# A change to a kernel

A Trainium2 kernel in raw Bass. Each change is traced through the code before it is run; then its result is given, and at the end why.

## The inputs

From the reference program:

~~~python
D_MODEL = 1024
BATCH = 1
SEQ = 256
DEPTH = 2
NORM_EPS = 1e-6
D_FF = 2816
FFN_RES_SCALE = 0.5
CONV_K = 4
SSD_HEADS = 16
SSD_HEAD_DIM = 64
SSD_WIDTH = SSD_HEADS * SSD_HEAD_DIM
SSD_GROUPS = 2
SSD_STATE = 128
SSD_CHUNK = 128
SSD_XBC = SSD_WIDTH + 2 * SSD_GROUPS * SSD_STATE
LRU_WIDTH = 1024
LRU_BLOCKS = 16
LRU_BLOCK_DIM = LRU_WIDTH // LRU_BLOCKS
LRU_C = 8.0
HYB_IN = SSD_WIDTH + SSD_XBC + SSD_HEADS + LRU_WIDTH + LRU_WIDTH
HYB_SPLITS = (SSD_WIDTH,
              SSD_WIDTH + SSD_XBC,
              SSD_WIDTH + SSD_XBC + SSD_HEADS,
              SSD_WIDTH + SSD_XBC + SSD_HEADS + LRU_WIDTH)
HYB_OUT = SSD_WIDTH + LRU_WIDTH
DIFF_HEADS = 8
DIFF_HEAD_DIM = 64
DIFF_WIDTH = DIFF_HEADS * 2 * DIFF_HEAD_DIM
Q_BLOCK = 128
ROPE_THETA = 500000.0
ROT_DIM = DIFF_HEAD_DIM // 4
N_EVEN = (DEPTH + 1) // 2
N_ODD = DEPTH // 2
kernel_name = "hybrid_ssd_rglru_diffattn_macaron"
~~~

The reference program's inputs, by name, type and shape:

~~~text
x: float32 [1, 256, 1024]
norm_ff1: float32 [2, 1024]
ffn1_gate: float32 [2, 1024, 2816]
ffn1_up: float32 [2, 1024, 2816]
ffn1_down: float32 [2, 2816, 1024]
norm_mix: float32 [2, 1024]
norm_ff2: float32 [2, 1024]
ffn2_gate: float32 [2, 1024, 2816]
ffn2_up: float32 [2, 1024, 2816]
ffn2_down: float32 [2, 2816, 1024]
hyb_w_in: float32 [1, 1024, 4624]
ssd_conv_w: float32 [1, 4, 1536]
ssd_conv_b: float32 [1, 1536]
ssd_dt_bias: float32 [1, 16]
ssd_a_log: float32 [1, 16]
ssd_d: float32 [1, 16]
ssd_norm: float32 [1, 1024]
lru_conv_w: float32 [1, 4, 1024]
lru_conv_b: float32 [1, 1024]
lru_w_ra: float32 [1, 16, 64, 64]
lru_b_ra: float32 [1, 1024]
lru_w_ix: float32 [1, 16, 64, 64]
lru_b_ix: float32 [1, 1024]
lru_lambda: float32 [1, 1024]
hyb_w_out: float32 [1, 2048, 1024]
dif_w_qkv: float32 [1, 1024, 3072]
dif_lq1: float32 [1, 64]
dif_lk1: float32 [1, 64]
dif_lq2: float32 [1, 64]
dif_lk2: float32 [1, 64]
dif_subln: float32 [1, 128]
dif_w_o: float32 [1, 1024, 1024]
final_norm: float32 [1024]
~~~

## The kernel

This version passes the check below. Parts that the changes do not touch are left out, as marked.

~~~python
import math
from contextlib import ExitStack
import numpy as np
import concourse.bass as bass
from concourse import mybir
P = 128
D, T, FF = 1024, 256, 2816
DT, FT = D // P, FF // P
TC = T // P
F32, F32R, BF16 = mybir.dt.float32, mybir.dt.float32r, mybir.dt.bfloat16
# ... lines 11 to 18 stand in the diff
XBC, LW = 1536, 1024
NX, NL = XBC // P, LW // P
HEADS, HD = 16, 64
AH = 8
COL_Z, COL_XBC, COL_DT = 0, 1024, 2560
COL_GATE, COL_XB = 2576, 3600
LAMBDA_INIT = 0.8 - 0.6 * math.exp(-0.3 * 1)
MASKED = -3.0e38
SQRT_UP = 2.0 ** 40
PHASES = [("ffn", 0), ("hyb", 0), ("ffn", 1), ("ffn", 2), ("att", 0), ("ffn", 3)]
PAIRS = {"ffn": FT + DT, "hyb": 18 + DT, "att": 12 + DT // 2}
# ... lines 30 to 40 left out
NCON = _at
# ... lines 42 to 48 left out
def trunk(nc, a, out, phases=PHASES):
    ctx = ExitStack()
    with ctx:
        def sb(name, shape, dt=F32):
            return ctx.enter_context(nc.sbuf_tensor(name, shape, dt))
        def sem(name):
            return ctx.enter_context(nc.semaphore(name))
        raw = sb("raw", [P, RING, SLOT])
        whi = sb("whi", [P, RING, SLOT], F32R)
        wlo = sb("wlo", [P, RING, SLOT], F32R)
        h = sb("h", [P, DT, T])
        xn = sb("xn", [P, DT, 2, T], F32R)
        hid = sb("hid", [P, FT, 2, T], F32R)
# ... lines 62 to 66 left out
        con = sb("con", [P, NCON])
        eps = sb("eps", [P, 1])
        arena = sb("arena", [P, 16272])
# ... lines 70 to 72 left out
        psum = ctx.enter_context(nc.psum_tensor("psum", [P, 8, 512], F32))
        banks = [psum[:, i, :] for i in range(8)]
        scores_ps = psum[:, 5:7, :]
        def cst(name):
            lo_, hi_ = CON[name]
            return con[:, lo_:hi_]
        ones = cst("ones")
        s_vec = sem("s_vec")
        s_ones = sem("s_ones")
        s_const = sem("s_const")
# ... lines 83 to 89 stand in the diff
        s_whi = sem("s_whi")
        s_wlo = sem("s_wlo")
        s_blk = sem("s_blk")
        s_h = sem("s_h")
        s_hr = sem("s_hr")
        s_xhi = sem("s_xhi")
        s_xlo = sem("s_xlo")
        s_sq = sem("s_sq")
# ... lines 98 to 111 left out
        s_gu = sem("s_gu")
        s_cor = sem("s_cor")
# ... lines 114 to 123 left out
            first.append(first[-1] + PAIRS[kind])
        def hidden_before(n):
            return FT * sum(1 for kind, _ in phases[:n] if kind == "ffn")
        gu = arena[:, 0:1024].rearrange("p (b g t) -> p b g t", b=2, g=2)
        act_g = arena[:, 1024:1536].rearrange("p (b t) -> p b t", b=2)
        hu = arena[:, 1536:2048].rearrange("p (b t) -> p b t", b=2)
        cor = arena[:, 2048:3072].rearrange("p (b g t) -> p b g t", b=2, g=2)
        fin = arena[:, 4096:4096 + DT * T].rearrange("p (d t) -> p d t", d=DT)
# ... lines 132 to 174 stand in the diff
            dve.tensor_tensor(wlo[:, s, 0:k * P], raw[:, s, 0:k * P], whi[:, s, 0:k * P].bitcast(F32),
                              ALU.subtract).then_inc(s_wlo, 1)
        def multiply(pe, b, s, k, x, k0, acc, start=True, stop=True, need=None, part=None):
            hi, lo = tile_of(whi, s, k), tile_of(wlo, s, k)
            pe.wait_ge(s_whi, b + 1)
            for j in part or range(k):
                t = k0 + j
                if need:
                    need(t)
                pe.matmul(acc, hi[:, j, :], x[:, t, 0, :], start=start and j == 0, stop=False)
                pe.matmul(acc, hi[:, j, :], x[:, t, 1, :], start=False, stop=False)
            pe.wait_ge(s_wlo, b + 1)
            for j in part or range(k):
                mm = pe.matmul(acc, lo[:, j, :], x[:, k0 + j, 0, :], start=False, stop=stop and j == k - 1)
            if j == k - 1:
                mm.then_inc(s_blk, 1)
        def multiply_wide(pe, b, s, k, x, k0, acc, start=True, stop=True, need=None, part=None, rounded_done=None,
                          rest=None):
            hi, lo = tile_of(whi, s, k), tile_of(wlo, s, k)
            pe.wait_ge(s_whi, b + 1)
            own = rest is not None
            rest = rest if own else acc[:, T:2 * T]
            for j in part or range(k):
                t = k0 + j
                if need:
                    need(t)
                mm = pe.matmul(acc, hi[:, j, :], x[:, t, :, :], start=start and j == 0,
                               stop=own and stop and j == k - 1)
            if rounded_done is not None:
                mm.then_inc(rounded_done, 1)
            pe.wait_ge(s_wlo, b + 1)
            for j in part or range(k):
                mm = pe.matmul(rest, lo[:, j, :], x[:, k0 + j, 0, :], start=own and start and j == 0,
                               stop=stop and j == k - 1)
            if j == k - 1:
                mm.then_inc(s_blk, 1)
        def early_tiles(n):
            late = 2 if n and phases[n - 1][0] == "att" else 1
            return range(0, DT - late), range(DT - late, DT)
        def wide(g, m):
            return banks[(2 + m, m)[g]]
        def rest_of(g):
            return banks[5 + g][:, 0:T]
# ... lines 218 to 223 stand in the diff
            return banks[pair % 2][:, :].rearrange("p (g t) -> p g t", g=2)
        def convert_hi(act, pair, k):
            for b in (2 * pair, 2 * pair + 1):
                split_hi(act, b, b % RING, k, b // RING)
# ... lines 228 to 236 stand in the diff
        def plain(split):
            split()
        def read_out(eng, pair):
            if pair < 0:
                return
            n = max(m for m in range(len(phases)) if first[m] <= pair)
            kind, j = phases[n][0], pair - first[n]
            inner = {"ffn": FT, "hyb": 18, "att": 12}[kind]
            if j >= inner:
                eng.wait_ge(s_h, DT * n + {"ffn": j - inner + 1, "hyb": j - inner - 1, "att": 2 * (j - inner + 1)}[kind])
            elif kind == "ffn":
                eng.wait_ge(s_gu, hidden_before(n) + j + 1)
            elif kind == "hyb":
                eng.wait_ge(s_pr, j + 1)
            elif j < AH:
# ... lines 252 to 254 left out
        def fresh(eng, n, d):
            if n == 0:
                eng.wait_ge(s_x[max(i for i, (k0, _) in enumerate(PARTS) if k0 <= d)], 16)
            else:
                eng.wait_ge(s_h, DT * (n - 1) + d + 1)
        def residual_hi(act, n, d):
            fresh(act, n, d)
            w = norm_weight(phases, n) + d
            if n == len(phases):
                act.activation(fin[:, d, :], h[:, d, :], ACT.Copy, scale=vec[:, w:w + 1]).then_inc(s_fw, 1)
                return
            act.activation(xn[:, d, 0, :], h[:, d, :], ACT.Copy, scale=vec[:, w:w + 1]).then_inc(s_xhi, 1)
            scalar_square(act, n, d)
        def residual_lo(dve, n, d):
# ... lines 269 to 272 left out
            dve.wait_ge(s_xhi, DT * n + d + 1)
            w = norm_weight(phases, n) + d
            dve.scalar_tensor_tensor(xn[:, d, 1, :], h[:, d, :], vec[:, w:w + 1],
                                     xn[:, d, 0, :].bitcast(F32), ALU.mult, ALU.subtract).then_inc(s_xlo, 1)
            vector_sum(dve, n, d)
        xsq = arena[:, 4096:4096 + DT * T].rearrange("p (d t) -> p d t", d=DT)
        def input_squares(act, d):
            act.activation(xsq[:, d:d + 2, :], h[:, d:d + 2, :], ACT.Square).then_inc(s_xsq, 1)
        def input_sums(dve, step):
            if step < 3:
                dve.wait_ge(s_xsq, step + 2)
                if step:
                    dve.wait_ge(s_xadd, step)
                dve.tensor_tensor(xsq[:, 0:2, :], xsq[:, 0:2, :], xsq[:, 2 * step + 2:2 * step + 4, :],
                                  ALU.add).then_inc(s_xadd, 1)
            else:
                dve.wait_ge(s_xadd, 3)
                dve.tensor_tensor(sumsq[:], xsq[:, 0, :], xsq[:, 1, :], ALU.add).then_inc(s_xadd, 1)
# ... lines 291 to 296 left out
        def residual_square(pool, n, d):
# ... lines 298 to 309 left out
            pool.tensor_tensor(sumsq[:], sumsq[:], sq[:], ALU.add).then_inc(s_acc, 1)
# ... lines 311 to 321 left out
        def vector_sum(dve, n, d):
# ... lines 323 to 326 left out
            dve.tensor_tensor(sumsq[:], sumsq[:], sq_slot(d), ALU.add).then_inc(s_acc, 1)
# ... lines 328 to 330 left out
        def token_sums(pe, n):
            if n:
                pe.wait_ge(s_acc, DT * (squares_before(n) + 1))
                pe.wait_ge(s_rms, n)
                if n == 1:
                    pe.wait_ge(s_const, 32)
            else:
                pe.wait_ge(s_xadd, 4)
                pe.wait_ge(s_ones, 16)
            pe.matmul(sums_bank(n), ones, sumsq[:], start=True, stop=True).then_inc(s_stat, 1)
# ... lines 341 to 345 left out
        def last_sums(pe):
# ... lines 347 to 351 left out
            for c in range(TC):
                mm = pe.matmul(banks[4 + c][:, 0:1], sq[:, c * P:(c + 1) * P], ones[:, 0:1], start=False, stop=True)
            mm.then_inc(s_lsum, 1)
        def last_root(act):
            act.wait_ge(s_lsum, 1)
            act.activation(last_rms, psum[:, 4:4 + TC, 0:1].rearrange("p c t -> p (c t)"), ACT.Sqrt, scale=1.0 / D,
                           bias=eps[:, 0:1]).then_inc(s_lrms, 1)
        def last_spread(pe):
            pe.wait_ge(s_lrb, 1)
            for c in range(TC):
                mm = pe.matmul(banks[6][:, c * P:(c + 1) * P], last_scale[:, c:c + 1].to_broadcast([P, P]), cst("ident"),
                               start=True, stop=True)
            mm.then_inc(s_lbc, 1)
# ... lines 365 to 371 left out
        def reciprocal_of_rows(dve, src, dst, turned, few, semaphore):
            base = turns[0]
            turns[0] += 2
            dve.transpose(turned, src).then_inc(s_turn, 1)
# ... lines 376 to 378 left out
            dve.transpose(blocks_of_32(dst), few.unsqueeze(2).to_broadcast([P, few.shape[1], 32])).then_inc(semaphore, 1)
# ... lines 380 to 382 left out
            reciprocal_of_rows(dve, rms[:], rb[:], rb[:], small[:, 150:158], s_rb)
            dve.wait_ge(s_rb, n + 1)
        def add_residual(dve, n, d, acc, scale):
            dve.wait_ge(s_acc, DT * squares_before(n) + d + 1)
            dve.scalar_tensor_tensor(h[:, d, :], acc, scale, h[:, d, :], ALU.mult, ALU.add).then_inc(s_h, 1)
        def ffn_matrices(i):
            pre = "ffn1" if i % 2 == 0 else "ffn2"
            return [a[f"{pre}_{m}"][i // 2] for m in ("gate", "up", "down")]
# ... lines 391 to 413 stand in the diff
                    load(sp, it * RING + (b0 + 2 * FT + s), s,
# ... lines 415 to 427 stand in the diff
                                  need=need, rounded_done=s_dhi if m else None, rest=rest_of(g))
# ... lines 429 to 467 stand in the diff
            read_out(pe, p1 - 2)
            down(p1, 0, lambda t: pe.wait_ge(s_hlo, hb + t + 1))
            down(p1 + 1, 1)
            with pe.Fori(1, DT // 2) as it:
                for g in range(2):
                    pe.wait_ge(s_h, it * 2 + (DT * n + g - 1))
# ... lines 474 to 482 stand in the diff
            def hidden_hi(q, g, j):
                act.wait_ge(s_hu, q + 1)
                act.activation(hid[:, bass.ds(j, 1), 0, :].rearrange("p a t -> p (a t)"), hu[:, g, :],
                               ACT.Copy).then_inc(s_hhi, 1)
            if n == 0:
                for i, (k0, k1) in enumerate(PARTS):
# ... lines 489 to 521 stand in the diff
                if e < 2:
                    corrections(p0 + FT - 2 + e, e)
                    silu(hb + FT - 2 + e, e)
                    hidden_hi(hb + FT - 2 + e, e, FT - 2 + e)
                else:
                    if n + 1 == len(phases) and e == 2:
                        act.activation(small[:, 4:5], eps[:, 0:1], ACT.Sqrt).then_inc(s_table, 1)
                    residual_hi(act, n + 1, e - 2)
                convert_hi(act, p0 + FT + e, KD)
                if n + 1 < len(phases) and phases[n + 1][0] == "hyb":
                    if e == 3:
                        lambda_exp_of_lru(act)
                    elif e == 4:
                        lambda_ln_of_lru(act)
            def left(d):
                def work(split):
                    residual_hi(act, n + 1, d)
                    split()
                return work
# ... lines 541 to 552 stand in the diff
            def product(q, g):
                dve.wait_ge(s_gn, q + 1)
                dve.wait_ge(s_silu, q + 1)
                dve.tensor_tensor(hu[:, g, :], act_g[:, g, :], gu[:, g, 1, :], ALU.mult).then_inc(s_hu, 1)
            def hidden_lo(q, g, j):
# ... lines 558 to 567 stand in the diff
                hidden_lo(q, g, it * 2 + (g - 2))
            if n == 0:
                for i, (k0, k1) in enumerate(PARTS):
# ... lines 571 to 599 stand in the diff
                if e < 2:
                    q = hb + FT - 2 + e
                    merge(p0 + FT - 2 + e, q, e)
                    normalize(q, e)
                    product(q, e)
                    hidden_lo(q, e, FT - 2 + e)
                else:
                    down_out(dve, n, e - 2)
                convert_lo(dve, p0 + FT + e, KD)
                if n + 1 < len(phases) and phases[n + 1][0] == "hyb":
                    if e == 2:
                        lambda_args(dve)
                    elif e == 4:
                        lambda_u(dve)
                    elif e == 5:
                        lambda_value_of_lru(dve)
            def left(d):
                def work(split):
                    down_out(dve, n, d)
                    split()
                return work
            return [left(DT - 2), left(DT - 1), plain, plain]
        def down_out(dve, n, d):
            p = first[n] + FT + d
            at = hidden_before(n) // FT * DT + d
# ... lines 625 to 627 left out
            acc = wide(0, d % 2)
            dve.scalar_tensor_tensor(h[:, d, :], acc[:, 0:T], 0.5, h[:, d, :], ALU.mult, ALU.add).then_inc(s_hr, 1)
            dve.wait_ge(s_hr, 2 * at + 1)
            dve.scalar_tensor_tensor(h[:, d, :], acc[:, T:2 * T], 0.5, h[:, d, :], ALU.mult, ALU.add).then_inc(s_hr, 1)
            dve.wait_ge(s_blk, 2 * p + 2)
            dve.wait_ge(s_hr, 2 * at + 2)
            dve.scalar_tensor_tensor(h[:, d, :], rest_of(d % 2), 0.5, h[:, d, :], ALU.mult, ALU.add).then_inc(s_h, 1)
# ... lines 635 to 751 left out
        XT_BANK = (4, 2, 7, 7)
# ... lines 753 to 779 left out
        def lambda_u(dve):
            dve.wait_ge(s_lme, 2)
            dve.tensor_scalar(lt[2], lt[1], 1.0, None, ALU.add).then_inc(s_lmu, 1)
# ... lines 783 to 797 left out
        def hyb_weights(pool):
            pool.memset(arena[:, 7168:9216], 0.0).then_inc(s_zero, 1)
# ... lines 800 to 830 left out
        def hyb_tensor(pe, n, i):
            p0 = first[n]
            def dt_product():
                pe.wait_ge(s_wdt, 1)
                for k in range(DT):
                    mm = pe.matmul(banks[3][0:2 * HEADS, :], wdt_parts[:, k, :], xn[:, k, :, :],
                                   start=k == 0, stop=k == DT - 1)
                mm.then_inc(s_dtp, 1)
# ... lines 839 to 842 left out
            def dt_to_tokens():
                pe.wait_ge(s_dtx, 1)
                pe.wait_ge(s_sel, 1)
                for c in range(TC):
                    for g in range(2):
                        mm = pe.matmul(dt_tok[:, c * HEADS:(c + 1) * HEADS], dt_parts[:, g, c * P:(c + 1) * P], part_sum,
                                       start=g == 0, stop=g == 1)
                mm.then_inc(s_dtt, 1)
# ... lines 851 to 857 left out
            def c_dot_b():
                pe.wait_ge(s_xc, 4)
                pe.wait_ge(s_rms, n + 1)
                for g in range(2):
                    bm, cm, out_ = xbc[:, 8 + g, :], xbc[:, 10 + g, :], cb_ps[:, g, :]
                    pe.matmul(out_[:, 0:T], bm[:, 0:P], cm, start=True, stop=True)
                    mm = pe.matmul(out_[:, T:T + P], bm[:, P:T], cm[:, P:T], start=True, stop=True)
                mm.then_inc(s_cbp, 1)
            def x_to_tokens(g):
# ... lines 867 to 872 left out
                for c in range(TC):
                    for m in range(2):
                        mm = pe.transpose(banks[XT_BANK[g]][:, (2 * c + m) * P:(2 * c + m + 1) * P],
                                          xbc[:, 2 * g + m, c * P:(c + 1) * P], ident)
                mm.then_inc(s_xtp, 1)
# ... lines 878 to 905 left out
            def group_sums():
                pe.wait_ge(s_gs, 2 * NL)
                for t in range(NL):
# ... lines 909 to 911 left out
                    mm = pe.matmul(banks[3 + g][:, 0:T], ones, sz[:, t, :], start=t % 4 == 0, stop=t % 4 == 3)
                    if t % 4 == 3:
                        mm.then_inc(s_ysum, 1)
# ... lines 915 to 928 left out
            for j in range(18):
                read_out(pe, p0 + j - 2)
                for m in range(2):
                    b = 2 * (p0 + j) + m
                    for part in early_tiles(n) if j + m == 0 else (None,):
                        multiply(pe, b, b % RING, DT, xn, 0, half(p0 + j, m),
                                 need=(lambda t: pe.wait_ge(s_xlo, DT * n + t + 1)) if j + m == 0 else None, part=part)
# ... lines 936 to 943 left out
            def out_block(k, part=None):
# ... lines 945 to 948 left out
                multiply(pe, b, b % RING, DT, hid, 8 * q, out_sum(d), start=q == 0, stop=q == 1,
                         need=ready if d == 0 else None, part=part)
# ... lines 951 to 960 left out
        def hyb_scalar(act, n, i, before):
# ... lines 962 to 984 left out
            def take_sums():
                act.wait_ge(s_sums, 1)
                act.activation(cs, sum_rows, ACT.Copy).then_inc(s_cs, 1)
                act.activation(tok[:, 2 * HEADS:], sum_tok, ACT.Copy).then_inc(s_tok, 1)
# ... lines 989 to 992 left out
            def take_cb_off():
                act.wait_ge(s_cbp, 1)
                act.activation(cbm[:, :, P:T], cb_ps[:, :, P:T], ACT.Copy).then_inc(s_cbo, 1)
# ... lines 996 to 1049 left out
            def lru_hi(k):
                act.wait_ge(s_yb, k + 1)
                for m in range(2):
                    act.activation(hid[:, 8 + 2 * k + m, 0, :], gate_of(k)[:, m, :], ACT.Copy).then_inc(s_bhi, 1)
# ... lines 1054 to 1060 left out
            def y_hi(t):
                act.wait_ge(s_yn, t + 1)
                act.activation(hid[:, t, 0, :], xbc[:, t, :], ACT.Copy).then_inc(s_yhi, 1)
# ... lines 1064 to 1100 left out
            def left(d):
                def work(split):
                    split()
                    residual_hi(act, n + 1, d)
                return work
# ... lines 1106 to 1114 left out
        def hyb_vector(dve, n, i, before):
            p0 = first[n]
            link = chain(dve, s_sp)
            def scaled(j, dst):
                dve.wait_ge(s_blk, 2 * (p0 + j) + 2)
                dve.tensor_tensor(dst, both(p0 + j), rb2, ALU.mult).then_inc(s_pr, 1)
            def conv_taps(j):
                for k in (2, 1, 0):
                    for m in range(2):
                        o, name, step, c = conv_tile(2 * j + m)
# ... lines 1125 to 1134 left out
            def dt_weights():
                dve.wait_ge(s_hw, 80)
                dve.wait_ge(s_blk, 2 * p0)
                top, rest = (wdt_parts[:, :, HEADS * g:HEADS * g + HEADS] for g in range(2))
# ... lines 1139 to 1172 left out
            def take_cb():
                dve.wait_ge(s_cbp, 1)
                dve.wait_ge(s_cbo, 1)
                blocks = cb_ps[:, :, 0:3 * P].rearrange("p g (c t) -> p g c t", c=3)[:, :, 0:3:2, :]
                dst = cbm.rearrange("p g (c t) -> p g c t", c=3)[:, :, 0:3:2, :]
                dve.tensor_tensor(dst, blocks, tri.unsqueeze(1).unsqueeze(1).to_broadcast([P, 2, 2, P]),
                                  ALU.mult).then_inc(s_cb, 1)
            def take_x(g):
                dve.wait_ge(s_xtp, g + 1)
                src = banks[XT_BANK[g]][:, :].rearrange("p (c q e) -> p c q e", c=TC, q=4)
# ... lines 1183 to 1324 left out
            def left(d):
                def work(split):
                    dve.wait_ge(s_blk, 2 * (p0 + 18) + OUT_BLOCKS.index((d, 1)) + 1)
                    add_residual(dve, n, d, out_sum(d), 1.0)
                    split()
                    residual_lo(dve, n + 1, d)
                return work
            def last(split):
                for d in (DT - 2, DT - 1):
                    dve.wait_ge(s_blk, 2 * (p0 + 18) + OUT_BLOCKS.index((d, 1)) + 1)
# ... lines 1335 to 1391 left out
        on, squares = (places[x].rearrange("p (b k e) -> p b k e", b=2, k=4) for x in ("on", "squares"))
        oss, orms, orb = (small[:, 42 + 8 * k:50 + 8 * k].rearrange("p (b k) -> p b k", b=2) for k in range(3))
        O_BANK, OT_BANK = (2, 5, 6, 2), (4, 4, 3, 5)
        VW = 4 * P
# ... lines 1396 to 1408 left out
        def turn(sp, t):
# ... lines 1410 to 1417 left out
        def att_sync(sp, n, i):
# ... lines 1419 to 1426 left out
            for g in range(2):
                for q in range(4):
                    if q % 2 == 0:
                        turn(sp, 4 + 2 * g + q // 2)
                    sp.wait_ge(s_wlo, b - RING + 1)
                    sp.dma_start(v_tile(raw, b), w[2 * P * q:2 * P * q + 2 * P, 2 * D + VW * g:2 * D + VW * g + VW]
                                 .rearrange("(k p) m -> p k m", p=P)).then_inc(s_raw[b % RING], 16)
# ... lines 1434 to 1437 left out
        def att_tensor(pe, n, i):
# ... lines 1439 to 1442 left out
            def scale_to_tokens():
                pe.wait_ge(s_lame, 1)
                pe.wait_ge(s_rb, n + 1)
                for c in range(TC):
                    mm = pe.matmul(banks[3][:, 2 + c:3 + c], rb[:, c * P:(c + 1) * P], ident[:, 0:1], start=True,
                                   stop=True)
                mm.then_inc(s_rbt, 1)
            def scores(t):
# ... lines 1451 to 1457 left out
                for rows, cols, at_, to in ((0, P, 0, P), (P, T, P, W3)):
                    for c in range(2):
                        q, k = (qr[64 * c:64 * c + 64, t % 2, g, :] for g in range(2))
                        mm = pe.matmul(banks[5 + c][:, at_:to], q[:, rows:rows + P], k[:, 0:cols], start=False,
                                       stop=to == W3)
                mm.then_inc(s_sc, 1)
            def weights_turned(t):
# ... lines 1465 to 1467 left out
                for k in range(3):
                    mm = pe.transpose(banks[7][:, k * P:k * P + P], aa[:, t % 2, k * P:k * P + P], ident)
                mm.then_inc(s_tr, 1)
            def outputs(i):
# ... lines 1472 to 1479 left out
                for m in range(2):
# ... lines 1481 to 1485 left out
                    mm = pe.matmul(o[:, P:T], ats[:, t, T:W3], v1, start=False, stop=True)
                mm.then_inc(s_o, 1)
            def outputs_turned(i):
# ... lines 1489 to 1493 left out
                for k in range(4):
                    mm = pe.transpose(banks[OT_BANK[i]][:, k * P:(k + 1) * P], on[:, i % 2, k, :], ident)
                mm.then_inc(s_ot, 1)
# ... lines 1497 to 1503 left out
            for j in range(AH):
                read_out(pe, p0 + j - 2)
                for m in range(2):
                    b = 2 * (p0 + j) + m
                    for part in early_tiles(n) if j + m == 0 else (None,):
                        multiply(pe, b, b % RING, DT, xn, 0, half(p0 + j, m),
                                 need=(lambda t: pe.wait_ge(s_xlo, DT * n + t + 1)) if j + m == 0 else None, part=part)
# ... lines 1511 to 1514 left out
            def v_block(g, q):
# ... lines 1516 to 1520 left out
                hi, lo = v_tile(whi, b), v_tile(wlo, b)
                pe.wait_ge(s_whi, b + 1)
# ... lines 1523 to 1527 left out
                pe.wait_ge(s_wlo, b + 1)
                for c in range(TC):
                    for k in range(2):
                        mm = pe.matmul(v_bank(n, g, c)[:, 0:VW], xn[:, 2 * q + k, 0, c * P:(c + 1) * P], lo[:, k, :],
                                       start=False, stop=q == 3 and k == 1)
                mm.then_inc(s_blk, 1)
# ... lines 1534 to 1552 left out
            def out_block(k, part=None):
# ... lines 1554 to 1561 left out
                multiply(pe, b, b % RING, DT, hid, 0, out_acc(n, k),
                         need=(lambda t: pe.wait_ge(s_olo, t // 2 + 1)) if k == 0 else None, part=part)
# ... lines 1564 to 1579 left out
        def att_scalar(act, n, i, before):
# ... lines 1581 to 1591 left out
            def take_weights(t):
                act.wait_ge(s_tr, t + 1)
                act.activation(ats[:, t, :], banks[7][:, 0:W3], ACT.Copy).then_inc(s_ats, 1)
            def take_scale():
                act.wait_ge(s_rbt, 1)
                act.activation(rtok, banks[3][:, 2:2 + TC], ACT.Copy).then_inc(s_rtok, 1)
            def take_qk(t):
                act.wait_ge(s_blk, 2 * (p0 + t) + 2)
# ... lines 1600 to 1602 left out
                act.activation(qk[:, t % 2, :, :], both(p0 + t), ACT.Copy).then_inc(s_qraw, 1)
            def take_v(g):
                act.wait_ge(s_blk, 2 * (p0 + AH) + 4 * g + 4)
# ... lines 1606 to 1622 left out
            def output_hi(i):
                act.wait_ge(s_ot, i + 1)
                act.activation(hid[:, 2 * i:2 * i + 2, 0, :], banks[OT_BANK[i]][:, :].rearrange("p (m t) -> p m t", m=2),
                               ACT.Copy, scale=wsub).then_inc(s_ohi, 1)
# ... lines 1627 to 1664 left out
            def left(e):
                def work(split):
                    for m in range(2):
                        residual_hi(act, n + 1, 2 * e + m)
                    split()
                return work
            return [left(2), plain, left(3), plain]
        def att_vector(dve, n, i, before):
# ... lines 1673 to 1680 left out
            def lambda_value():
                dve.wait_ge(s_lame, 1)
                dve.tensor_tensor(lam, lexp[:, 0:1], lexp[:, 1:2], ALU.subtract).then_inc(s_lam, 1)
                dve.wait_ge(s_lam, 2)
                dve.tensor_scalar(lam, lam, LAMBDA_INIT, None, ALU.add).then_inc(s_lam, 1)
# ... lines 1686 to 1692 left out
            def rope(t):
# ... lines 1694 to 1703 left out
                dve.tensor_tensor(qr[:, t % 2, :, :], t1, t2, ALU.add).then_inc(s_qr, 1)
# ... lines 1705 to 1711 left out
            def head_weights(t):
# ... lines 1713 to 1722 left out
                for qb, (lo, hi) in enumerate(QB):
                    link(dve.tensor_scalar(tmp[:, lo:hi], pr[:, b, 1, lo:hi], rc[:, b, 2 * qb + 1:2 * qb + 2], lam,
                                           ALU.mult, ALU.mult))
                    link(dve.scalar_tensor_tensor(aa[:, b, lo:hi], pr[:, b, 0, lo:hi], rc[:, b, 2 * qb:2 * qb + 1],
                                                  tmp[:, lo:hi], ALU.mult, ALU.subtract))
# ... lines 1728 to 1735 left out
            def output_lo(i):
                dve.wait_ge(s_ohi, i + 1)
                dve.scalar_tensor_tensor(hid[:, 2 * i:2 * i + 2, 1, :],
                                         banks[OT_BANK[i]][:, :].rearrange("p (m t) -> p m t", m=2), wsub,
                                         hid[:, 2 * i:2 * i + 2, 0, :].bitcast(F32), ALU.mult,
                                         ALU.subtract).then_inc(s_olo, 1)
            def split_out(k):
                b = 2 * (p0 + 12) + k
                split_lo(dve, b, b % RING, DT)
# ... lines 1745 to 1753 left out
            begin_lo(dve, p0, DT, before)
# ... lines 1755 to 1774 left out
            def out_pair(e, between=lambda: None):
                p = p0 + 12 + e
                dve.wait_ge(s_blk, 2 * p + 2)
# ... lines 1778 to 1784 left out
            def left(e):
                def work(split):
                    out_pair(e)
                    split()
                return work
            return [left(2), left(3), plain, plain]
# ... lines 1791 to 1795 left out
        def _(sp):
            for n, (kind, i) in enumerate(phases):
                {"ffn": ffn_sync, "hyb": hyb_sync, "att": att_sync}[kind](sp, n, i)
            for i, (d0, d1) in enumerate(OUTS):
# ... lines 1800 to 1803 left out
        def _(pe):
            pe.wait_ge(s_warm, 1)
            for i in range(WARM):
                pe.matmul(banks[7][:, 0:T], rb[:, 0:P], rb[:], start=True, stop=True)
            for n, (kind, i) in enumerate(phases):
                {"ffn": ffn_tensor, "hyb": hyb_tensor, "att": att_tensor}[kind](pe, n, i)
            last_sums(pe)
            last_spread(pe)
        @block.scalar
        def _(act):
# ... lines 1814 to 1819 stand in the diff
                before = {"ffn": ffn_scalar, "hyb": hyb_scalar, "att": att_scalar}[kind](act, n, i, before)
            nothing = lambda: None
            for left in before[:2]:
                left(nothing)
            last_square(act)
            for left in before[2:]:
                left(nothing)
            last_root(act)
        @block.vector
        def _(dve):
# ... lines 1830 to 1832 left out
            before = []
            for n, (kind, i) in enumerate(phases):
                before = {"ffn": ffn_vector, "hyb": hyb_vector, "att": att_vector}[kind](dve, n, i, before)
            for left in before:
                left(lambda: None)
# ... lines 1838 to 1845 left out
        def _(pool):
            for n in range(len(phases) + 1):
                for d in range(DT) if n else ():
                    residual_square(pool, n, d)
                if n == 0:
                    pool.wait_ge(s_gu, 4)
# ... lines 1852 to 1859 left out
def tables():
    con = np.zeros((P, NCON), np.float32)
    def put(name, v):
        con[:, CON[name][0]:CON[name][1]] = v
# ... lines 1864 to 1872 left out
    for c in range(P // hd):
        for r in range(half):
            lo, hi = c * hd + r, c * hd + half + r
            cos[lo] = cos[hi] = np.cos(ang[:, r])
            sin[lo] = sin[hi] = np.sin(ang[:, r])
            sin[lo] = -sin[lo]
    put("cos", cos)
    put("sin", sin)
    return con
def kernel(**inputs):
# ... lines 1883 to 1891 left out
    arrays = {
# ... lines 1893 to 1896 left out
        "con": tables(),
# ... lines 1898 to 1907 left out
~~~

## The check

Each version is built for the chip and then run in the instruction-level simulator with its race detector on. The run must end, and the outputs must be finite and agree with the reference within bounds. A version can fail by a data race, a semaphore race, a deadlock, NaN or inf, wrong values, a read of memory that it has not written, or a refusal by the build. The simulator fills memory that was never written with NaN and refuses most reads of bytes that still belong to an earlier tile. The race detector takes semaphore waits and drains, with what follows from them, as order. Queue order serves between TensorE's matmuls and transposes, except in the row-tile case below; on another engine it does not order a compute instruction's write after an earlier compute instruction's read, whatever the distance. It also counts as data races, when nothing orders them, two engines on one PSUM bank and 32-partition quadrant, reads included; two matmuls from different row tiles of one tiling mode into one bank and quadrant; and two Pool instructions in which different Q7 cores both read or both write the same 16 partitions, the cores being counted from each operand's start partition. A wait on an engine's compute instruction covers its earlier compute instructions. Most reads of SBUF or PSUM bytes last written under another tensor's name are refused, padding included.

## Change 1, to the kernel above

~~~diff
--- before.py
+++ after.py
@@ -11,8 +11,9 @@
 ALU, ACT, AX = mybir.AluOpType, mybir.ActivationFunctionType, mybir.AxisListType.X
 EPS = 1e-6
 RING = 4
-WARM = 5
-PARTS = ((0, 2), (2, 4), (4, 6), (6, 7), (7, 8))
+WARM = 4
+PARTS = ((0, 1), (1, 2), (2, 4), (4, 6), (6, 8))
+STAGED = 9216
 KD = FT // 2
 SLOT = KD * P
 SLOT_IN = DT * P
@@ -83,7 +84,8 @@
         s_x = [sem(f"s_x{i}") for i in range(len(PARTS))]
         s_eps = sem("s_eps")
         s_raw = [sem(f"s_raw{i}") for i in range(RING)]
-        s_part = [sem(f"s_part{i}") for i in range(len(PARTS) - 1)]
+        s_staged = [sem(f"s_staged{i}") for i in range(RING)]
+        s_part = [sem(f"s_part{i}") for i in range(len(PARTS))]
         s_dhi = sem("s_dhi")
         s_phi = sem("s_phi")
         s_plo = sem("s_plo")
@@ -132,43 +134,58 @@
         rb2 = rb[:].unsqueeze(1).to_broadcast([P, 2, T])
         def tile_of(buf, s, k):
             return buf[:, s, 0:k * P].rearrange("p (k m) -> p k m", k=k)
-        def load(sp, b, s, src, k, ring_full=True):
-            if ring_full and not (isinstance(b, int) and b < RING):
+        def load(sp, b, s, src, k):
+            if isinstance(b, int) and b < 3 * RING:
+                sp.wait_ge(s_wlo, RING)
+            else:
                 sp.wait_ge(s_wlo, b - RING + 1)
             sp.dma_start(tile_of(raw, s, k), src).then_inc(s_raw[s], 16)
         LAST = len(PARTS) - 1
+        X_BY_SYNC = 2
         OUTS = ((0, 1), (1, 2), (2, 4), (4, 6), (6, 8))
         def part_of(buf, i):
             k0, k1 = PARTS[i]
-            return buf[:, 0:2, k0 * P:k1 * P]
+            return buf[:, 0:RING, k0 * P:k1 * P]
         def load_part(sp, i, gate, up):
             k0, k1 = PARTS[i]
-            for s, w in enumerate((gate, up)):
-                sp.dma_start(tile_of(raw, s, DT)[:, k0:k1, :], w[k0 * P:k1 * P, 0:P]
-                             .rearrange("(k p) m -> p k m", p=P)).then_inc(s_part[i] if i < LAST else s_raw[s], 16)
+            for k in range(k0, k1):
+                for s, w in enumerate((gate, up)):
+                    dst = raw[:, s:RING:2, k * P:(k + 1) * P]
+                    src = w[k * P:(k + 1) * P, 0:2 * P].rearrange("p (b m) -> p b m", b=2)
+                    sp.dma_start(dst, src).then_inc(s_part[i], 16)
         def part_hi(act, i):
+            act.wait_ge(s_part[i], 32 * (PARTS[i][1] - PARTS[i][0]))
             if i < LAST:
-                act.wait_ge(s_part[i], 32)
                 act.activation(part_of(whi, i), part_of(raw, i), ACT.Copy).then_inc(s_phi, 1)
             else:
-                act.wait_ge(s_raw[0], 16)
-                act.wait_ge(s_raw[1], 16)
-                act.activation(part_of(whi, i), part_of(raw, i), ACT.Copy).then_inc(s_whi, 2)
+                act.activation(part_of(whi, i), part_of(raw, i), ACT.Copy).then_inc(s_whi, RING)
         def part_lo(dve, i):
             src, top = part_of(raw, i), part_of(whi, i).bitcast(F32)
             if i < LAST:
                 dve.wait_ge(s_phi, i + 1)
                 dve.tensor_tensor(part_of(wlo, i), src, top, ALU.subtract).then_inc(s_plo, 1)
             else:
-                dve.wait_ge(s_whi, 2)
-                dve.tensor_tensor(part_of(wlo, i), src, top, ALU.subtract).then_inc(s_wlo, 2)
+                dve.wait_ge(s_whi, RING)
+                dve.tensor_tensor(part_of(wlo, i), src, top, ALU.subtract).then_inc(s_wlo, RING)
+        def staged(s):
+            return arena[:, STAGED + s * SLOT_IN:STAGED + (s + 1) * SLOT_IN]
+        def load_staged(sp, s, w, c):
+            sp.dma_start(staged(s).rearrange("p (k m) -> p k m", k=DT),
+                         w[:, c:c + P].rearrange("(k p) m -> p k m", p=P)).then_inc(s_staged[s], 16)
+        def staged_hi(act, s):
+            act.wait_ge(s_blk, s + 1)
+            act.wait_ge(s_staged[s], 16)
+            act.activation(whi[:, s, 0:SLOT_IN], staged(s), ACT.Copy).then_inc(s_whi, 1)
+        def staged_lo(dve, s):
+            dve.wait_ge(s_whi, RING + s + 1)
+            dve.tensor_tensor(wlo[:, s, 0:SLOT_IN], staged(s), whi[:, s, 0:SLOT_IN].bitcast(F32),
+                              ALU.subtract).then_inc(s_wlo, 1)
         def load_x(sp, i, k0, k1):
             tiles = slice(k0, k1)
             sp.dma_start(h[:, tiles, :], a["xT"].rearrange("(d p) t -> p d t", p=P)[:, tiles, :]).then_inc(s_x[i], 16)
-        def split_hi(act, b, s, k, turn, ring_full=True):
-            if ring_full and not (isinstance(b, int) and b < RING):
-                act.wait_ge(s_blk, b - RING + 1)
-            act.wait_ge(s_raw[s], turn * 16 + 16)
+        def split_hi(act, b, s, k, turn):
+            act.wait_ge(s_blk, b - RING + 1)
+            act.wait_ge(s_raw[s], turn * 16 - 16)
             act.activation(whi[:, s, 0:k * P], raw[:, s, 0:k * P], ACT.Copy).then_inc(s_whi, 1)
         def split_lo(dve, b, s, k):
             dve.wait_ge(s_whi, b + 1)
@@ -218,6 +235,9 @@
         def wide_parts(g):
             pair = psum[:, 2:4, :] if g == 0 else psum[:, 0:2, :]
             return pair[:, :, 0:T], pair[:, :, T:2 * T]
+        def third_parts(g):
+            pair = psum[:, 6:8, :]
+            return pair[:, :, 0:T], pair[:, :, T:2 * T]
         def half(pair, m):
             return banks[pair % 2][:, m * T:(m + 1) * T]
         def both(pair):
@@ -228,9 +248,9 @@
         def convert_lo(dve, pair, k):
             for b in (2 * pair, 2 * pair + 1):
                 split_lo(dve, b, b % RING, k)
-        def begin_hi(act, p0, k, before, ring_full=True):
+        def begin_hi(act, p0, k, before):
             for b, left in zip(range(2 * p0, 2 * p0 + RING), before):
-                left(lambda: split_hi(act, b, b % RING, k, b // RING, ring_full))
+                left(lambda: split_hi(act, b, b % RING, k, b // RING))
         def begin_lo(dve, p0, k, before):
             for b, left in zip(range(2 * p0, 2 * p0 + RING), before):
                 left(lambda: split_lo(dve, b, b % RING, k))
@@ -391,23 +411,25 @@
         def ffn_sync(sp, n, i):
             gate, up, down = ffn_matrices(i)
             b0 = 2 * first[n]
-            def gate_up(it, ring_full):
+            def gate_up(it):
                 for s in range(RING):
                     c = it * (2 * P) + (s // 2) * P
                     load(sp, it * RING + (b0 + s), s,
-                         (gate, up)[s % 2][:, bass.ds(c, P)].rearrange("(k p) m -> p k m", p=P), DT, ring_full)
+                         (gate, up)[s % 2][:, bass.ds(c, P)].rearrange("(k p) m -> p k m", p=P), DT)
             if n == 0:
                 for i, (k0, k1) in enumerate(PARTS):
-                    load_x(sp, i, k0, k1)
+                    if i < X_BY_SYNC:
+                        load_x(sp, i, k0, k1)
                     load_part(sp, i, gate, up)
-                for s, w in ((2, gate), (3, up)):
-                    load(sp, s, s, w[:, P:2 * P].rearrange("(k p) m -> p k m", p=P), DT)
-                sp.dma_start(con[:, 0:P], a["con"][:, 0:P]).then_inc(s_ones, 16)
-                gate_up(1, True)
+                for s in range(RING):
+                    load_staged(sp, s, (gate, up)[s % 2], 2 * P + (s // 2) * P)
+                    if s == 1:
+                        sp.dma_start(con[:, 0:P], a["con"][:, 0:P]).then_inc(s_ones, 16)
+                gate_up(2)
                 sp.dma_start(con[:, P:NCON], a["con"][:, P:NCON]).then_inc(s_const, 16)
                 sp.dma_start(heads[:], a["heads"]).then_inc(s_const, 16)
-            with sp.Fori(2 if n == 0 else 0, FT // 2) as it:
-                gate_up(it, True)
+            with sp.Fori(3 if n == 0 else 0, FT // 2) as it:
+                gate_up(it)
             with sp.Fori(0, DT // 2) as it:
                 for s in range(RING):
                     rows = down[(s % 2) * KD * P:(s % 2 + 1) * KD * P, :]
@@ -415,13 +437,13 @@
                          rows[:, bass.ds(it * (2 * P) + (s // 2) * P, P)].rearrange("(k p) m -> p k m", p=P), KD)
         def ffn_tensor(pe, n, i):
             p0, p1, hb = first[n], first[n] + FT, hidden_before(n)
-            def gate_up(p, g, need=None, before_up=lambda: None):
+            def gate_up(p, g, need=None, before_up=lambda: None, acc=None):
                 for m in range(2):
                     if m == 1:
                         before_up()
                     for part in early_tiles(n) if need and m == 0 else (None,):
-                        multiply_wide(pe, p * 2 + m, 2 * g + m, DT, xn, 0, wide(g, m), need=need if m == 0 else None,
-                                      part=part)
+                        multiply_wide(pe, p * 2 + m, 2 * g + m, DT, xn, 0, acc[m] if acc else wide(g, m),
+                                      need=need if m == 0 else None, part=part)
             def down(p, g, need=None):
                 for m in range(2):
                     multiply_wide(pe, p * 2 + m, 2 * g + m, KD, hid, m * KD, wide(0, g), start=m == 0, stop=m == 1,
@@ -429,39 +451,49 @@
             def zero_products(count):
                 for _ in range(count):
                     pe.matmul(banks[7][:, 0:P], rb[:, 0:P], rb[:, 0:P], start=True, stop=True)
-            def first_pair():
-                hi, lo = (part.rearrange("p s (k m) -> p s k m", k=DT) for part in (whi[:, 0:2, 0:SLOT_IN], wlo[:, 0:2, 0:SLOT_IN]))
+            def first_pairs():
+                hi, lo = (buf[:, 0:RING, 0:SLOT_IN].rearrange("p s (k m) -> p s k m", k=DT) for buf in (whi, wlo))
+                def rounded(blocks, tiles):
+                    for b in blocks:
+                        for t in tiles:
+                            pe.wait_ge(s_xlo, t + 1)
+                            pe.matmul(wide(b // 2, b % 2), hi[:, b, t, :], xn[:, t, :, :], start=t == 0, stop=False)
+                def rests(blocks, tiles):
+                    for b in blocks:
+                        for t in tiles:
+                            mm = pe.matmul(wide(b // 2, b % 2)[:, T:2 * T], lo[:, b, t, :], xn[:, t, 0, :], start=False,
+                                           stop=t == DT - 1)
+                        if t == DT - 1:
+                            mm.then_inc(s_blk, 1)
                 for i, (k0, k1) in enumerate(PARTS):
                     tiles = range(k0, k1)
                     if i == 0:
-                        for d in range(k1):
-                            pe.wait_ge(s_xhi, d + 1)
-                            zero_products(2)
-                    elif i == 1:
+                        pe.wait_ge(s_xhi, 1)
                         zero_products(2)
-                        pe.wait_ge(s_xlo, k1)
-                        zero_products(2)
-                    pe.wait_ge(*((s_phi, i + 1) if i < LAST else (s_whi, 2)))
-                    for m in range(2):
-                        for t in tiles:
-                            pe.wait_ge(s_xlo, t + 1)
-                            pe.matmul(wide(0, m), hi[:, m, t, :], xn[:, t, :, :], start=t == 0, stop=False)
-                    pe.wait_ge(*((s_plo, i + 1) if i < LAST else (s_wlo, 2)))
-                    for m in range(2):
-                        for t in tiles:
-                            mm = pe.matmul(wide(0, m)[:, T:2 * T], lo[:, m, t, :], xn[:, t, 0, :], start=False, stop=t == DT - 1)
-                        if i == LAST:
-                            mm.then_inc(s_blk, 1)
+                    if i < LAST:
+                        pe.wait_ge(s_phi, i + 1)
+                        rounded(range(RING), tiles)
+                        pe.wait_ge(s_plo, i + 1)
+                        rests(range(RING), tiles)
+                    else:
+                        pe.wait_ge(s_whi, RING)
+                        rounded(range(0, 2), tiles)
+                        pe.wait_ge(s_wlo, RING)
+                        rests(range(0, 2), tiles)
+                        rounded(range(2, RING), tiles)
+                        rests(range(2, RING), tiles)
             if n:
                 read_out(pe, p0 - 2)
                 gate_up(p0, 0, lambda t: pe.wait_ge(s_xlo, DT * n + t + 1), lambda: read_out(pe, p0 - 1))
                 token_sums(pe, n)
                 gate_up(p0 + 1, 1)
             else:
-                first_pair()
-                zero_products(5)
-                gate_up(p0 + 1, 1, before_up=lambda: token_sums(pe, n))
-            with pe.Fori(1, FT // 2) as it:
+                first_pairs()
+                gate_up(p0 + 2, 0, acc=(banks[6], banks[7]))
+                token_sums(pe, n)
+                pe.wait_ge(s_gu, 2)
+                gate_up(p0 + 3, 1)
+            with pe.Fori(1 if n else 2, FT // 2) as it:
                 for g in range(2):
                     pe.wait_ge(s_gu, it * 2 + (hb + g - 1))
                     gate_up(it * 2 + (p0 + g), g)
@@ -474,9 +506,9 @@
                     down(it * 2 + (p1 + g), g)
         def ffn_scalar(act, n, i, before):
             p0, t0, hb = first[n], 2 * first[n] // RING, hidden_before(n)
-            def corrections(p, g):
+            def corrections(p, g, parts=wide_parts):
                 act.wait_ge(s_blk, p * 2 + 2)
-                act.activation(cor[:, g, :, :], wide_parts(g)[1], ACT.Copy).then_inc(s_cor, 1)
+                act.activation(cor[:, g, :, :], parts(g)[1], ACT.Copy).then_inc(s_cor, 1)
             def silu(q, g):
                 act.wait_ge(s_gn, q + 1)
                 act.activation(act_g[:, g, :], gu[:, g, 0, :], ACT.Silu).then_inc(s_silu, 1)
@@ -489,33 +521,29 @@
                     for d in range(k0, k1):
                         residual_hi(act, 0, d)
                     part_hi(act, i)
-                for d in (0, 2, 4):
-                    input_squares(act, d)
-                split_hi(act, 2, 2, DT, 0)
+                input_squares(act, 0)
+                input_squares(act, 2)
+                staged_hi(act, 0)
+                corrections(p0, 0)
+                staged_hi(act, 1)
+                corrections(p0 + 1, 1)
+                input_squares(act, 4)
                 input_squares(act, 6)
-                split_hi(act, 3, 3, DT, 0)
-                corrections(p0, 0)
-                split_hi(act, 4, 0, DT, 1)
+                staged_hi(act, 2)
+                staged_hi(act, 3)
                 token_rms(act, n)
-                split_hi(act, 5, 1, DT, 1)
-                corrections(p0 + 1, 1)
-                silu(hb, 0)
-                hidden_hi(hb, 0, 0)
-                split_hi(act, 6, 2, DT, 1)
-                split_hi(act, 7, 3, DT, 1)
-                split_hi(act, 8, 0, DT, 2)
-                silu(hb + 1, 1)
-                hidden_hi(hb + 1, 1, 1)
+                for g in range(2):
+                    silu(hb + g, g)
+                    hidden_hi(hb + g, g, g)
             else:
                 begin_hi(act, p0, DT, before)
                 token_rms(act, n)
             for it in range(1 if n else 2, FT // 2):
                 for g in range(2):
                     for m in range(2):
-                        if n or it * 4 + 2 * g + m != 8:
-                            split_hi(act, it * 4 + (2 * p0 + 2 * g + m), 2 * g + m, DT, it + t0)
+                        split_hi(act, it * 4 + (2 * p0 + 2 * g + m), 2 * g + m, DT, it + t0)
                         if m == 0:
-                            corrections(it * 2 + (p0 - 2 + g), g)
+                            corrections(it * 2 + (p0 - 2 + g), g, third_parts if n == 0 and (it, g) == (2, 0) else wide_parts)
                     silu(it * 2 + (hb - 2 + g), g)
                     hidden_hi(it * 2 + (hb - 2 + g), g, it * 2 + (g - 2))
             for e in range(DT):
@@ -541,12 +569,12 @@
             return [left(DT - 2), plain, left(DT - 1), plain]
         def ffn_vector(dve, n, i, before):
             p0, hb = first[n], hidden_before(n)
-            def merge(p, q, g, early=False):
+            def merge(p, q, g, early=False, parts=wide_parts):
                 dve.wait_ge(s_blk, p * 2 + 2)
                 if not early:
                     dve.wait_ge(s_hlo, q - 1)
                 dve.wait_ge(s_cor, q + 1)
-                dve.tensor_tensor(gu[:, g, :, :], wide_parts(g)[0], cor[:, g, :, :], ALU.add).then_inc(s_gu, 1)
+                dve.tensor_tensor(gu[:, g, :, :], parts(g)[0], cor[:, g, :, :], ALU.add).then_inc(s_gu, 1)
             def normalize(q, g):
                 dve.wait_ge(s_gu, q + 1)
                 dve.tensor_tensor(gu[:, g, :, :], gu[:, g, :, :], rb2, ALU.mult).then_inc(s_gn, 1)
@@ -558,10 +586,10 @@
                 dve.wait_ge(s_hhi, q + 1)
                 v = hid[:, bass.ds(j, 1), :, :].rearrange("p a b t -> p (a b) t")
                 dve.tensor_tensor(v[:, 1, :], hu[:, g, :], v[:, 0, :].bitcast(F32), ALU.subtract).then_inc(s_hlo, 1)
-            def step(it, g, early=False):
+            def step(it, g, parts=wide_parts):
                 q = it * 2 + (hb - 2 + g)
                 split_lo(dve, it * 4 + (2 * p0 + 2 * g), 2 * g, DT)
-                merge(it * 2 + (p0 - 2 + g), q, g, early)
+                merge(it * 2 + (p0 - 2 + g), q, g, False, parts)
                 normalize(q, g)
                 split_lo(dve, it * 4 + (2 * p0 + 2 * g + 1), 2 * g + 1, DT)
                 product(q, g)
@@ -571,29 +599,28 @@
                     for d in range(k0, k1):
                         residual_lo(dve, 0, d)
                     part_lo(dve, i)
+                staged_lo(dve, 0)
+                merge(p0, hb, 0, True)
+                staged_lo(dve, 1)
+                merge(p0 + 1, hb + 1, 1, True)
                 input_sums(dve, 0)
                 input_sums(dve, 1)
-                split_lo(dve, 2, 2, DT)
+                staged_lo(dve, 2)
                 input_sums(dve, 2)
                 input_sums(dve, 3)
-                split_lo(dve, 3, 3, DT)
-                merge(p0, hb, 0, True)
-                split_lo(dve, 4, 0, DT)
+                staged_lo(dve, 3)
                 token_scale(dve, n)
-                normalize(hb, 0)
-                split_lo(dve, 5, 1, DT)
-                merge(p0 + 1, hb + 1, 1, True)
-                product(hb, 0)
-                hidden_lo(hb, 0, 0)
-                split_lo(dve, 6, 2, DT)
-                normalize(hb + 1, 1)
-                split_lo(dve, 7, 3, DT)
-                product(hb + 1, 1)
-                hidden_lo(hb + 1, 1, 1)
+                for g in range(2):
+                    normalize(hb + g, g)
+                for g in range(2):
+                    product(hb + g, g)
+                    hidden_lo(hb + g, g, g)
+                step(2, 0, third_parts)
+                step(2, 1)
             else:
                 begin_lo(dve, p0, DT, before)
                 token_scale(dve, n)
-            with dve.Fori(2 if n == 0 else 1, FT // 2) as it:
+            with dve.Fori(3 if n == 0 else 1, FT // 2) as it:
                 for g in range(2):
                     step(it, g)
             for e in range(DT):
@@ -1814,6 +1841,8 @@
             act.dma_start(vec[:], a["vec"]).then_inc(s_vec, 16)
             act.wait_ge(s_eps, 1)
             act.activation(small[:, 0:1], eps[:, 0:1], ACT.Sqrt).then_inc(s_table, 1)
+            for i in range(X_BY_SYNC, len(PARTS)):
+                load_x(act, i, *PARTS[i])
             act.wait_ge(s_vec, 16)
             before = []
             for n, (kind, i) in enumerate(phases):
~~~

### Trace

1. The hunks in order.
- Constants: `WARM` 4; `PARTS` becomes (0,1),(1,2),(2,4),(4,6),(6,8); `STAGED = 9216` is an arena column.
- Semaphores: four `s_staged` are added and `s_part` has five entries instead of four.
- Helpers: `load` waits `s_wlo >= RING` for int b < 12; `load_part` fills four raw slots; `part_hi`/`part_lo` cover four slots; `staged*` are new; `split_hi` waits `turn * 16 - 16`.
- `third_parts` reads banks 6 and 7; `begin_hi` loses `ring_full`.
- `ffn_sync`: SP loads x parts 0 and 1; blocks 4..7 go to arena; ring loads start at block 8.
- `ffn_tensor`: `first_pairs` does blocks 0..3; pair 2 goes to banks 6, 7; pair 3 to banks 0, 1; the loop starts at 2.
- `ffn_scalar`, `ffn_vector`: new prologue order; pair 2 is read by `third_parts`; the DVE loop starts at 3.
- ACT queue: issues x parts 2..4.

2. First loads. For each k and s, `dst = raw[:, s:RING:2, k * P:(k + 1) * P]` takes columns 0:256 of `w`, split (b m). Gate goes to slots 0 and 2, up to slots 1 and 3, so slots 0..3 are gate0, up0, gate1, up1. Partitions come from dim 0 on the SBUF side. Each k adds 32 to `s_part[i]`, and the wait is `32 * (PARTS[i][1] - PARTS[i][0])`: 32, 32, 64, 64, 64. Do several DMAs on one semaphore make that wait unsafe? The Trainium skill's DMA page warns of intermediate counts; this wait is the complete total of everything ever posted to that semaphore, so it closes.

3. x loads. `fresh` picks the last part with k0 <= d: d=0→0, 1→1, 2,3→2, 4,5→3, 6,7→4. SP issues 0 and 1; ACT issues `range(X_BY_SYNC, len(PARTS))`, which is 2, 3, 4. Each part is loaded once, and ACT issues before its first `fresh` wait, so no self-wait arises.

4. Conversion counts. `part_hi` gives `s_phi` 1..4, then `s_whi` 4; `part_lo` gives `s_plo` 1..4, then `s_wlo` 4. `staged_hi` takes `s_whi` to 8, with `staged_lo` waiting 5..8. The next is `split_hi` at it=2, block 8, and `split_lo` waits `b + 1` = 9. Block numbers and counts agree.

5. `s_raw`. Blocks 0..7 no longer post there, so block 8 (turn 2) is the first on slot 0: 2·16−16 = 16. Block 12 wants 32. For later phases turn = b // 4, still two turns fewer. Do attention's v tiles fit? Their SP load posts `s_raw[b % RING]`; their hi conversion stands in left-out lines, so any direct wait there cannot be judged.

6. Raw reuse. `gate_up(2)` has b = 8..11, all ints below 12, waiting `s_wlo >= 4`. That follows the last `part_lo`, which followed the earlier ones on DVE and waited for every `part_hi` through `s_phi`/`s_whi`. All readers of raw are ordered. At it=3, b is symbolic: b=12 waits 9, when block 8 was split. The last trip it=10 loads 40..43. ACT splits 8..43 and DVE steps 2..10, the same set.

7. Arena. `staged(3)` ends at 9216 + 4·1024 = 13312 < 16272. `xsq` is 4096:6144 and `cor` ends at 3072. Could hybrid weights land on 9216:13312 early? Pool's `pool.wait_ge(s_gu, 4)` precedes its omitted work. The fourth merge is in `step(2, 1)` on DVE, after `staged_lo(3)`, which waited for `staged_hi(3)`. If the loads follow that wait they are ordered; the printed memset ends at 9216 in any case.

8. Overwriting whi and wlo. `staged_hi(act, s)` waits `s_blk >= s + 1`. In `first_pairs` the last part posts in order 0, 1, 2, 3: `rests(range(0, 2))`, then `rests(range(2, RING))`, each on the block's final lo product. So slot s is no longer read by PE. DVE's read of whi in `part_lo` is covered, as PE waited `s_wlo >= RING`. `staged_lo` waits on `staged_hi`, which carries the `s_blk` order to wlo. Block 8 waits `s_blk >= 5`, block 4 finished, and its PE wait on `s_wlo` 5 covers `staged_lo(0)`.

9. First accumulation. `wide(b // 2, b % 2)` gives banks 2, 3, 0, 1 for b = 0..3. Each bank gets one `start` at t=0 over all 512 columns; the lo products add to T:2T. Four banks each hold one open group, so the zero-region rule in the Trainium skill's PSUM page is respected. `rounded` waits `s_xlo` per t and `s_phi`; `rests` waits `s_plo`. Part 4 waits 4 on both. For parts before the last t never reaches 7, so no early increment.

10. Pair 2 in banks 6, 7. `acc=(banks[6], banks[7])` supplies gate and up; `third_parts` returns the same two banks' halves. Bank 7 held the warm and zero products, written by the same TensorE queue and read by none; `start=True` resets it. Does `token_sums` hit bank 6 or 7 before pair 2 is merged? `sums_bank` is left out, so its bank cannot be named; if it were 6 or 7 the sum would erase pair 2's data. No printed line shows that.
ACT reads after `s_blk >= 6`, DVE after `s_cor >= 3`, so those readers never share the bank at one time. Later, `rest_of(1)` uses bank 6 in `down`, long after `s_gu` 3 was waited for by PE at it=2.

11. Bank reuse on PE. Pair 3 writes banks 0, 1 after `pe.wait_ge(s_gu, 2)`, pair 1's merge. Pair 4 (it=2, g=0) writes banks 2, 3 after `s_gu >= 3`, stronger than pair 0 needs. Pair 5 writes 0, 1 after `s_gu >= 4`, pair 3's merge. Pair 6 waits 5, pair 4's merge. The ACT correction reads are covered because each merge waited `s_cor`.

12. Can the prologue lock up?
- ACT: squares 0, 2; staged_hi 0 (`s_blk` 1); corrections 0 (`s_blk` 2); staged_hi 1; corrections 1 (`s_blk` 4); squares 4, 6; staged_hi 2, 3; `token_rms`.
- DVE: staged_lo 0; merge 0 (`s_cor` 1); staged_lo 1; merge 1; sums 0, 1 (`s_xsq` 2, 3); staged_lo 2 (`s_whi` 7); sum 2 (`s_xsq` 4); sum 3; staged_lo 3; `token_scale`.
- PE: blocks 0..3 need none of the staged work; pair 2 needs `s_whi`/`s_wlo` 6; `token_sums` needs `s_xadd` 4 and `s_ones`; then `s_gu` 2 and pair 3 with counts 7, 8.

Every wait points to an earlier item of its own or another list, or to a load. `token_rms` needs sums posted after pair 2, and pair 2 needs only staged 0 and 1. SP's staged loads wait for nothing, and `gate_up(2)` needs only `s_wlo` 4. No cycle.

13. Small buffers. `cor[:, 0]` is rewritten for pair 2 after ACT's `silu(hb, 0)` waited `s_gn` 1, hence after merge 0. `gu[:, 0]` is rewritten by `step(2, 0)` after `s_hlo >= 1`, which covers product 0 and, through `s_silu`, ACT's read. `hu` is covered by the same wait. `act_g` is covered by ACT's wait on `s_hu`. `normalize` of both groups precedes both products; each product waits its own `s_gn` and `s_silu`. At it=3, g=0, q=4 waits `s_hlo >= 3`: the same pattern.

14. `rb`. `zero_products(2)` reads it early; `token_scale` writes it after the chain PE `s_stat`, ACT, DVE, so PE's earlier reads are ordered. `xsq` products precede the sums by `s_xsq`, and each sum waits the previous `s_xadd`.

15. Build matters. The new ACT and DVE operands are 3-D SBUF patterns, or the PSUM pattern of `wide_parts` two banks up, and the merge has one PSUM input. `then_inc(..., RING)` follows the earlier multi-count form. Semaphores grow by five; the total cannot be formed. No SBUF tensor grows.

16. Forecast. Slots, counts and trips agree, and every new access has an ordering wait. The riskiest new access is pair 2 in banks 6 and 7, closed for its readers by `s_blk` 6 and `s_cor` 3, and for the later reuse by PE's `s_gu` waits. What remains are the left-out `sums_bank` and v conversion. The version is expected to pass.

Verdict before the run: it passes the check (chance of passing: 85 in 100).

### Result

The version passed the check. It also gave the right result on a Trainium2 chip.

## Why change 1 passed

A near version failed with a semaphore race:

~~~text
SemaphoreRace: Activation (I-5077) waits for semaphore $109 s_raw0 >= 16, which can be met by SP (I-70) (incremented it to 16) and also by SP (I-76) (incremented it to 32): on hardware the wait may pass after either.
~~~

From that version to this one:

~~~diff
--- before.py
+++ after.py
@@ -85,4 +85,5 @@
         s_eps = sem("s_eps")
         s_raw = [sem(f"s_raw{i}") for i in range(RING)]
+        s_staged = [sem(f"s_staged{i}") for i in range(RING)]
         s_part = [sem(f"s_part{i}") for i in range(len(PARTS))]
         s_dhi = sem("s_dhi")
@@ -171,8 +172,8 @@
         def load_staged(sp, s, w, c):
             sp.dma_start(staged(s).rearrange("p (k m) -> p k m", k=DT),
-                         w[:, c:c + P].rearrange("(k p) m -> p k m", p=P)).then_inc(s_raw[s], 16)
+                         w[:, c:c + P].rearrange("(k p) m -> p k m", p=P)).then_inc(s_staged[s], 16)
         def staged_hi(act, s):
             act.wait_ge(s_blk, s + 1)
-            act.wait_ge(s_raw[s], 16)
+            act.wait_ge(s_staged[s], 16)
             act.activation(whi[:, s, 0:SLOT_IN], staged(s), ACT.Copy).then_inc(s_whi, 1)
         def staged_lo(dve, s):
@@ -185,5 +186,5 @@
         def split_hi(act, b, s, k, turn):
             act.wait_ge(s_blk, b - RING + 1)
-            act.wait_ge(s_raw[s], turn * 16)
+            act.wait_ge(s_raw[s], turn * 16 - 16)
             act.activation(whi[:, s, 0:k * P], raw[:, s, 0:k * P], ACT.Copy).then_inc(s_whi, 1)
         def split_lo(dve, b, s, k):
~~~

The place most likely to break was the completion count of the weight DMAs. Blocks 4..7 now go to the arena, and the ring loads of blocks 8..11 follow on the same slots. `load` lets those go at `sp.wait_ge(s_wlo, RING)`, that is, once the first four blocks are split, and nothing there waits for `staged_hi`.

In the near version the staged load and the ring load both incremented `s_raw[s]`, and `staged_hi` waited `act.wait_ge(s_raw[s], 16)`. Two DMAs could be in flight on one semaphore. The message says so: the wait for `s_raw0 >= 16` can be met by SP (I-70), to 16, and also by SP (I-76), to 32. These are the staged load of slot 0 and block 8's load, the first two increments of `s_raw[0]` in that version.

This version posts the staged load on `s_staged[s]`, so only that DMA can meet `act.wait_ge(s_staged[s], 16)`. Block 8 becomes the first increment of `s_raw[0]`, hence `turn * 16 - 16` = 16. Block 12's load waits `s_wlo >= 9`, after block 8 was converted, so ring loads of one slot never overlap.

The deciding rule is in the message and in the Trainium skill's DMA page: two DMAs in flight must not share a semaphore that is waited on part-way.

The trace in hindsight. The forecast was right. Step 5 recounts `s_raw` correctly ("block 8 (turn 2) is the first on slot 0") and step 6 has the early release of the ring loads, `s_wlo >= 4`. No step joins them: none says that a separate `s_staged` is what keeps block 8's load from meeting the staged wait. Step 2 treats shared counts only for `s_part`, where the complete total is awaited. Step 16 names banks 6 and 7 as the riskiest access, while the near version broke at the DMA count. One detail of step 15 is false: `third_parts` reads `psum[:, 6:8, :]`, which is four banks above the `psum[:, 2:4, :]` of `wide_parts(0)`, not two, and the staged operands are 2-D, not 3-D; neither slip changes the outcome. Steps 5, 7, 10 and 15 rested on left-out lines or totals: the v conversion, Pool's work, `sums_bank` and the semaphore total; the passes in the simulator and on the chip leave no fault there.

To carry over. When a change adds a second DMA stream beside a slot's ring loads, check whether the ring load's increment is ordered neither after the staged DMA's wait nor after the staged DMA's own increment; if so, and the staged wait does not take the total of both, either order the ring load after that wait or give the two separate semaphores, and with separate semaphores the ring's expected counts must drop by the loads moved away.
